# A change to a kernel

A Trainium2 kernel in raw Bass. Each change is traced through the code before it is run; then its result is given, and at the end why.

## The inputs

From the reference program:

~~~python
D_MODEL = 2048
BATCH = 1
SEQ = 256
DEPTH = 2
GRID_W = 64
CTX_LEN = 256
N_MIXERS = 2
EPS = 1e-6
GLA_HEADS = 4
GLA_KEY_DIM = D_MODEL // 2
GLA_VAL_DIM = D_MODEL
GLA_DK = GLA_KEY_DIM // GLA_HEADS
GLA_DV = GLA_VAL_DIM // GLA_HEADS
GLA_GATE_RANK = 16
GLA_GATE_NORM = 16.0
GLA_CHUNK = 64
GLA_IN_DIM = 2 * GLA_KEY_DIM + 2 * GLA_VAL_DIM
DIFF_HEAD_DIM = 128
DIFF_HEADS = D_MODEL // (2 * DIFF_HEAD_DIM)
DIFF_VAL_DIM = 2 * DIFF_HEAD_DIM
DIFF_WIDTH = DIFF_HEADS * DIFF_VAL_DIM
DIFF_IN_DIM = 4 * DIFF_WIDTH
Q_BLOCK = 128
ROPE_BASE = 10000.0
kernel_name = "hybrid_gla_diffattn_prefix_dit"
_drawn_inputs = setup_inputs
def setup_inputs(seed: int = 0) -> dict:
    key = jax.random.key(seed)
    ks = jax.random.split(key, 24)
    n_a = (DEPTH + N_MIXERS - 1) // N_MIXERS
    n_b = DEPTH // N_MIXERS
    nrm = jax.random.normal
    f32 = jnp.float32
    D = D_MODEL
    return {
        "x": nrm(ks[0], (BATCH, SEQ, D), f32),
        "c": nrm(ks[1], (BATCH, D), f32),
        "ctx": nrm(ks[2], (BATCH, CTX_LEN, D), f32),
        "c_ctx": nrm(ks[3], (D,), f32),
        "norm_w": 1.0 + 0.02 * nrm(ks[4], (DEPTH, D), f32),
        "ada_w": nrm(ks[5], (DEPTH, D, 3 * D), f32) * D ** -0.5,
        "ada_b": 0.02 * nrm(ks[6], (DEPTH, 3 * D), f32),
        "gla_w_in": nrm(ks[7], (n_a, D, GLA_IN_DIM), f32) * D ** -0.5,
        "gla_gate_a1": nrm(ks[8], (n_a, 2, D, GLA_GATE_RANK), f32) * D ** -0.5,
        "gla_gate_a2": nrm(ks[9], (n_a, 2, GLA_GATE_RANK, GLA_KEY_DIM), f32) * GLA_GATE_RANK ** -0.5,
        "gla_gate_b": 0.1 * nrm(ks[10], (n_a, 2, GLA_KEY_DIM), f32),
        "gla_gn_w": 1.0 + 0.02 * nrm(ks[11], (n_a, GLA_DV), f32),
        "gla_w_out": nrm(ks[12], (n_a, GLA_VAL_DIM, D), f32) * GLA_VAL_DIM ** -0.5,
        "diff_w_in": nrm(ks[13], (n_b, D, DIFF_IN_DIM), f32) * D ** -0.5,
        "diff_qn_w": 1.0 + 0.02 * nrm(ks[14], (n_b, 2, DIFF_HEAD_DIM), f32),
        "diff_kn_w": 1.0 + 0.02 * nrm(ks[15], (n_b, 2, DIFF_HEAD_DIM), f32),
        "diff_lam": 0.1 * nrm(ks[16], (n_b, 4, DIFF_HEAD_DIM), f32),
        "diff_subln_w": 1.0 + 0.02 * nrm(ks[17], (n_b, DIFF_VAL_DIM), f32),
        "diff_w_out": nrm(ks[18], (n_b, DIFF_WIDTH, D), f32) * DIFF_WIDTH ** -0.5,
    }
def setup_inputs(seed=0):
    import zlib
    import numpy as np
    out = dict(_drawn_inputs(seed))
    spreads = {}
    factors = {'norm_w': 3.164,
     'gla_gn_w': 5.721,
     'diff_qn_w': 8.0,
     'diff_kn_w': 8.0,
     'diff_subln_w': 8.0}
    for name, (base, spread) in spreads.items():
        noise = np.random.default_rng([zlib.crc32(name.encode()), seed]).standard_normal(out[name].shape)
        drawn = base * np.exp(spread * noise) if base else spread * noise
        out[name] = __import__('jax').numpy.asarray(drawn.astype(out[name].dtype))
    for name, factor in factors.items():
        out[name] = (out[name] * factor).astype(out[name].dtype)
    return out
~~~

## The kernel

This version passes the check below. Parts that the changes do not touch are left out, as marked.

~~~python
import math
from contextlib import ExitStack
import numpy as np
import concourse.bass as bass
from concourse import mybir
F32 = mybir.dt.float32
F32R = mybir.dt.float32r
I32 = mybir.dt.int32
ACT = mybir.ActivationFunctionType
ALU = mybir.AluOpType
AX = mybir.AxisListType
P = 128
D = 2048
NT = 4
TOK = NT * P
X0, X1, C0, C1 = range(NT)
NK = D // P
CW = 512
PAIRS = NK // 2
RING = 4
# ... lines 21 to 23 left out
G_HEADS, G_DK, G_DV, G_RANK = 4, 256, 512, 16
G_NORM = 16.0
HALF = 64
A_HEADS, A_D, A_DV = 8, 128, 256
LAMBDA_INIT = 0.8 - 0.6 * math.exp(-0.3)
OUT0 = 3 * G_HEADS
DIFF = OUT0 + 4
OUT1 = DIFF + 2 * A_HEADS
CHUNKS = OUT1 + 4
QUADS = 32
HALF_COLS = D // 2
# ... lines 35 to 37 left out
def weigh_places():
    at_ = []
# ... lines 40 to 61 left out
def weigh_table():
    table = []
    for c, p, n in weigh_places():
        at_ = c * PAIRS + p
# ... lines 66 to 79 left out
GROUPS = ((0, 2, 0, 4), (2, 2, 4, 8), (4, 4, 8, 16), (8, 4, 16, 24), (12, 4, 24, 32))
# ... lines 81 to 96 left out
def seq(c, p):
    if c == OPEN:
        return 4 * (p // 2) + 2 + p % 2
    return 4 * (p // 2) + p % 2 if c == 0 else (c + 1) * PAIRS + p
# ... lines 101 to 113 left out
def out1_pair(s):
    if s < 14:
        return s % 2, s // 2
    if s < 21:
        return 2, s - 14
    if s < 24:
        return s - 21, 7
    return s // 8, s % 8
OUT1_DONE = (22, 23, 24, 32)
OUT1_BANKS = ((0, 1), (2, 3), (4, 7), (0, 1))
# ... lines 124 to 131 left out
class Steps:
    def __init__(self, eng, sem):
        self.eng, self.sem, self.n = eng, sem, 0
    def step(self, ins):
        ins.then_inc(self.sem, 1)
        self.n += 1
    def wait(self):
        self.eng.wait_ge(self.sem, self.n)
def build(nc, io, out):
    with ExitStack() as ctx:
        def sb(name, shape, dt=F32):
            return ctx.enter_context(nc.sbuf_tensor(name, shape, dt))
        def sem(name):
            return ctx.enter_context(nc.semaphore(name))
        hi = sb("acts_hi", [P, NK, TOK], F32R)
        lo = sb("acts_lo", [P, NK, TOK], F32R)
        w_hi = sb("w_hi", [P, RING, 2, CW], F32R)
        w_lo = sb("w_lo", [P, RING, 2, CW], F32R)
# ... lines 150 to 215 left out
        v_hi = nc.alloc_sbuf_tensor_at("v_hi", [P, NT, D], F32R, offset=u_at)[:, :, 3 * CW:D]
# ... lines 217 to 224 left out
        yrow = view(6144, NT, CW)
# ... lines 226 to 246 left out
        gate1 = ada_w[:, 0].rearrange("p j n -> p (j n)")
        ada_acc = ada_w[:, 0].rearrange("p (m b) n -> p m (b n)", m=2)
        ada_tile = ada_w[:, 1].rearrange("p (i b) n -> p i (b n)", i=2)
        bank = [ctx.enter_context(nc.psum_tensor(f"bank{i}", [P, CW], F32)) for i in range(8)]
# ... lines 251 to 255 left out
        raw_in = [sem(f"raw_in{i}") for i in range(RING)]
# ... lines 257 to 276 left out
        w_split = sem("w_split")
        pair_done = sem("pair_done")
        acc_ok = sem("acc_ok")
# ... lines 280 to 310 left out
        gate_dram = nc.dram_tensor("gate_dram", (2, 2, D), F32, kind="Internal").ap()
# ... lines 312 to 318 left out
        qT_hi_ok, qT_ok = sem("qT_hi_ok"), sem("qT_ok")
        s_ok = sem("s_ok")
        max_ok = sem("max_ok")
        p_ok = sem("p_ok")
        a_ok = sem("a_ok")
        at_t = sem("at_t")
        aT_hi_ok, v1_hi_ok = sem("aT_hi_ok"), sem("v1_hi_ok")
        aT_ok = sem("aT_ok")
        pv_ok = sem("pv_ok")
        ut0_t, uT0_ok = sem("ut0_t"), sem("uT0_ok")
        ut_t = sem("ut_t")
        u1T_ok = sem("u1T_ok")
# ... lines 331 to 336 stand in the diff
        CONSTS = 3 * 16 + 5
        @block.sync
        def _(sp):
            sp.sem_inc(w_split, RING)
            sp.sem_inc(pair_done, RING)
            aw0 = io["ada_w"][0].rearrange("(k p) (s n) -> p k s n", p=P, n=D)
            def startup_quad(n):
                slot, _ = startup_slot(n)
                if 4 <= n < 7:
                    sp.wait_ge(ada_used, n - 3)
                elif 7 <= n < 11:
                    sp.wait_ge(xt_ok, NK)
                elif 11 <= n < 13:
                    sp.wait_ge(ada_used, n - 6)
                elif n >= 13:
                    sp.wait_ge(ada_used, n - 5)
                first, count, begin, _ = GROUPS[group_of(n)]
                i, cols = n - begin, slice(first * P, (first + count) * P)
                quad = quad_slot[slot] if count == 4 else quad_slot[slot].rearrange("p j (a n) -> p (j a) n", a=2)
                for k in range(8 // count):
                    sp.dma_start(quad[:, 2 * k:2 * k + 2], aw0[:, 8 // count * i + k, 0:2, cols])\
                        .then_inc(ada_in[slot], 16)
            def modulation_tile(m):
                i, k = m // NK, m % NK
                layer, part = ((0, 2), (1, 0), (1, 1), (1, 2))[i // 2]
                if m < 2:
                    sp.wait_ge(ada_used, QUADS)
                else:
                    sp.wait_ge(weighed, m - 1)
                first = part * D + i % 2 * HALF_COLS
                sp.dma_start(ada_tile[:, m % 2], io["ada_w"][layer][k * P:(k + 1) * P, first:first + HALF_COLS])\
                    .then_inc(tile_in[m % 2], 16)
            def gate_biases(layer):
                for j in range(4):
                    for cond in range(2):
                        sp.dma_start(gate_sums[sum_row(j, cond):sum_row(j, cond) + 1],
                                     io["ada_b"][layer:layer + 1, 2 * D + j * CW:2 * D + (j + 1) * CW])\
                            .then_inc(gate_b_in, 16)
            sp.dma_start(ident[:], io["ident"]).then_inc(ident_in, 16)
            for t in range(NT):
                src = io["x"][0] if t < C0 else io["ctx"][0]
                sp.dma_start(u[:, t, :], src[(t % 2) * P:(t % 2 + 1) * P, :]).then_inc(x_in[t], 16)
                if t == 1:
# ... lines 380 to 383 left out
                    ):
                        sp.dma_start(dst, src).then_inc(vec_in, 16)
            def load_pair(c, p, parts):
                s = seq(c, p) % RING
                sp.wait_ge(w_split, seq(c, p) + 1)
                for dst, src in parts(p, raw[:, s]):
                    sp.dma_start(dst, src).then_inc(raw_in[s], 16)
            def side_by_side(w, first, second, width2=CW // 2):
                n = CW // 2
                def parts(p, slot):
                    return [(slot[:, :, n:n + width2], w[:, 2 * p:2 * p + 2, bass.ds(second, width2)]),
                            (slot[:, :, 0:n], w[:, 2 * p:2 * p + 2, bass.ds(first, n)])]
                return parts
            def one_range(w, first):
                def parts(p, slot):
                    return [(slot, w[:, 2 * p:2 * p + 2, bass.ds(first, CW)])]
                return parts
            def load_chunk(c, parts, following):
                for p in range(PAIRS):
                    if p < RING:
                        if c > 0:
                            load_pair(c, p + RING, parts)
                    elif following is not None:
                        load_pair(c + 1, p - RING, following)
                    for m in range(WEIGHS):
                        if c * PAIRS + p == (6 if m < 2 else WEIGH_AT[m - 2]):
# ... lines 410 to 420 left out
            def gla_head(h, following):
                if h > 0:
                    sp.wait_ge(logit_ok, h * 4)
                else:
                    sp.wait_ge(const_in, CONSTS)
                    gate_biases(0)
                for row in range(0, P, G_RANK):
                    dr = row // (2 * G_RANK) % 2
                    sp.dma_start(a2[row:row + G_RANK],
# ... lines 430 to 437 left out
            def k_and_v(h):
                return side_by_side(wd, h * A_DV + D, h * A_DV + 2 * D)
            def attention_head(h, following):
                c = h * 2 + DIFF
                q_and_g = side_by_side(wd, h * A_DV, h * A_DV + 3 * D)
# ... lines 443 to 447 left out
            for n in range(QUADS):
                startup_quad(n)
                if n in BEHIND:
                    c, p = BEHIND[n]
                    if p == 0:
                        sp.wait_ge(ada_used, 4 if c == 0 else 7)
# ... lines 454 to 459 left out
                out0(j, one_range(wo, (j + 1) * CW))
            out0(3, k_and_v(0))
            sp.wait_ge(gate_out, 8 * 16)
            gate_biases(1)
            for h in range(0, A_HEADS - 1):
                attention_head(h, k_and_v(h + 1))
            def out1(i):
                def parts(p, slot):
                    j, kp = out1_pair(i * PAIRS + p)
                    return [(slot, w1[:, 2 * kp:2 * kp + 2, j * CW:(j + 1) * CW])]
                return parts
            attention_head(A_HEADS - 1, out1(0))
# ... lines 472 to 477 stand in the diff
            pool.memset(d1m[:], 0.0).then_inc(const_in, 1)
            pool.memset(d2m[:], 0.0).then_inc(const_in, 1)
            pool.memset(silu_p[:, :, 2:32], 0.0).then_inc(const_in, 1)
            pool.memset(gate_sums[:], 0.0).then_inc(const_in, 1)
        @block.scalar
        def _(act):
            st = Steps(act, act_step)
            def log_and_exp():
                act.preload_act_table_set("natural_log_exp_and_others")
            def split(c, p):
                s, w = seq(c, p) % RING, width(c)
                act.wait_ge(raw_in[s], landed(c, p))
                act.wait_ge(pair_done, seq(c, p) + 1)
                act.activation(w_hi[:, s, :, 0:w], raw[:, s, :, 0:w], ACT.Copy).then_inc(w_hi_ok, 1)
                for i in BY_ACT:
                    if SUM_OUT[i] == c * PAIRS + p:
# ... lines 494 to 497 left out
            def rsqrt(n, width):
                act.wait_ge(mean_ok, n)
                st.step(act.activation(stat[:, 3, 0:width], stat[:, 1, 0:width], ACT.Ln))
                st.wait()
                act.activation(stat[:, 2, 0:width], stat[:, 3, 0:width], ACT.Exp, scale=-0.5).then_inc(rs_ok, 1)
            def row_squares():
                for t in range(NT):
                    act.wait_ge(x_in[t], 16)
                    act.activation(hi[:, 4 * t:4 * t + 4, :].rearrange("p k n -> p (k n)"), u[:, t, :], ACT.Square,
# ... lines 507 to 518 left out
            act.dma_start(work[0:2 * NK, NT * D:NT * D + P * G_RANK],
# ... lines 520 to 534 left out
            def first_highs(g):
                first, count, _, _ = GROUPS[g]
                for k in range(first, first + count):
                    act.wait_ge(hf_ok, k + 1)
                    act.activation(hi[:, k, :], xT[:, k], ACT.Copy).then_inc(hi_ok, 1)
# ... lines 540 to 564 left out
            def decays(h, n):
                b = bcum[:, n, :]
                act.wait_ge(d_ok, h * 4 + (n + 1))
                st.step(act.activation(k2, q2, ACT.Exp, scale=-1.0 / G_NORM))
# ... lines 569 to 575 left out
                st.wait()
# ... lines 577 to 582 left out
            def high_out0(p):
                for k in (2 * p, 2 * p + 1):
                    act.wait_ge(uT0_ok, k + 1)
                    act.wait_ge(pair_done, seq(OUT0 - 1, p) + (1 + RING))
                    act.activation(hi[:, k, :], uT0[:, k // 4, k % 4], ACT.Copy).then_inc(hi_ok, 1)
            def high_last(i):
                act.wait_ge(ut0_t, 12 + i + 1)
                act.activation(hi[:, 12 + i, :], bank[4 + i % 3][:], ACT.Copy,
                               scale=cols1[:, V_GN + i:V_GN + i + 1]).then_inc(hi_ok, 1)
            def gla_head(h, first):
                c = h * 3
                if not first:
                    splits(c, range(4, 8))
                splits(c + 1, range(0, 1))
                if first:
# ... lines 598 to 606 left out
                for n in range(4):
                    act.wait_ge(logit_out, h * 4 + (n + 1))
                    st.step(act.activation(ln_t[:, n], bcum[:, n], ACT.Abs))
                    st.wait()
                    st.step(act.activation(ln_t[:, n], ln_t[:, n], ACT.Exp, scale=-1.0))
                    st.wait()
# ... lines 613 to 619 left out
                for t in range(NT):
                    if t == NT - 1:
                        act.wait_ge(pair_done, seq(c + 1, PAIRS - 1) + (1 + RING))
                    else:
                        act.wait_ge(acc_ok, h * 9 + (3 + t + 1))
# ... lines 625 to 643 left out
                for t in range(NT):
                    if t == NT - 1:
                        act.wait_ge(pair_done, seq(c + 2, PAIRS - 1) + (1 + RING))
                    else:
                        act.wait_ge(acc_ok, c * 3 + (6 + t + 1))
# ... lines 649 to 660 left out
            def load_residual(j):
                act.wait_ge(acts_ok, NK + 12)
                cols = slice(j * CW, (j + 1) * CW)
                for t in range(NT):
                    src = io["x"][0] if t < C0 else io["ctx"][0]
                    act.dma_start(u[:, t, cols], src[(t % 2) * P:(t % 2 + 1) * P, cols]).then_inc(xres_in, 16)
# ... lines 667 to 677 left out
            def gate1_rows():
                act.wait_ge(gate_out, 12 * 16)
                act.dma_start(gate1, gate_dram[1, 0].partition_broadcast(P)).then_inc(gate1_in, 16)
# ... lines 681 to 698 left out
            def high1(m, k):
                act.wait_ge(x1s_ok[m], k + 1)
                x = slice(m * 2 * P, (m + 1) * 2 * P)
                act.activation(hi[:, k, x], x1T[:, k, x], ACT.Identity, bias=mod[:, 2, k, m:m + 1]).then_inc(hi1_ok[m], 1)
# ... lines 703 to 731 left out
            split(DIFF, 1)
            highs1(0, range(0, 3))
            split(DIFF, 2)
            highs1(0, range(3, 4))
            split(DIFF, 3)
# ... lines 737 to 741 left out
            splits(DIFF, range(4, 6))
            for k in range(8, NK):
                high1(0, k)
                high1(1, k)
                if k in (9, 11):
                    split(DIFF, (k + 3) // 2)
# ... lines 748 to 765 left out
            def values_high(h):
                for i, t in enumerate(kv_order(h)):
                    if i == NT - 1:
                        act.wait_ge(pair_done, seq(h * 2 + DIFF, PAIRS - 1) + (1 + RING))
                    else:
                        act.wait_ge(acc_ok, h * 4 + 3 * DIFF + (i + 1))
                    act.activation(v1_hi[:, t], bank[t][:, A_DV:CW], ACT.Copy).then_inc(v1_hi_ok, 1)
            def high_out1(p):
                for k in (2 * p, 2 * p + 1):
                    if p < 7:
                        act.wait_ge(u1T_ok, p + 1)
                        act.wait_ge(pair_done, seq(OUT1 - 1, p) + (1 + RING))
                    else:
                        act.wait_ge(u1T_ok, A_HEADS)
                    act.activation(hi[:, k, 0:2 * P], uT1[:, k], ACT.Copy).then_inc(hi_ok, 1)
            def rope_rows():
                act.wait_ge(acts1_ok[1], NK)
                for i, name in enumerate(("cos", "sin", "cos", "sin")):
# ... lines 784 to 788 left out
            def attention_head(h, before):
                c = h * 2 + DIFF
# ... lines 791 to 810 left out
                if h == A_HEADS - 1:
# ... lines 812 to 824 left out
            for h in range(1, A_HEADS):
                attention_head(h, True)
                if h == A_HEADS - 2:
# ... lines 828 to 831 left out
            for p in range(4, 7):
                split(OUT1, p)
                high_out1(p)
                if p == 4:
                    keys_high(A_HEADS - 1)
            queries_high(A_HEADS - 1)
            splits(OUT1, range(7, 8))
            splits(OUT1 + 1, range(0, 2))
            softmax(A_HEADS - 1, range(0, 2))
            splits(OUT1 + 1, range(2, 3))
            softmax(A_HEADS - 1, range(2, 4))
            splits(OUT1 + 1, range(3, 7))
            weights_high(A_HEADS - 1)
            splits(OUT1 + 1, range(7, 8))
            splits(OUT1 + 2, range(0, 1))
            rsqrt(A_HEADS * 3 + BATCH, 2)
            splits(OUT1 + 2, range(1, 5))
            high_out1(7)
            splits(OUT1 + 2, range(5, 8))
            def store(j):
                act.wait_ge(y_ok, j * 2 + 2)
                for t in range(2):
                    act.dma_start(out[0][t * P:(t + 1) * P, bass.ds(j * CW, CW)], yrow[:, 2 * (j % 2) + t]).then_inc(y_out[j % 2], 16)
            splits(OUT1 + 3, range(4))
            store(0)
            store(1)
# ... lines 858 to 866 stand in the diff
                for n in range(from_, to):
                    slot, _ = startup_slot(n)
                    g = group_of(n)
                    _, count, begin, end = GROUPS[g]
                    i, per = n - begin, 8 // count
                    pe.wait_ge(ada_in[slot], quad_landed(n))
                    if i == 0 and g == 1:
                        pe.wait_ge(lam_e, 1)
                    elif i == 0 and g >= 2:
                        pe.wait_ge(ada_taken, g - 1)
                    quad = quad_slot[slot] if count == 4 else quad_slot[slot].rearrange("p j (a n) -> p (j a) n", a=2)
                    for k in range(per):
                        for m in range(2):
                            row = 32 * (2 * (k % 2) + m)
                            last = pe.matmul(bank[6 + g % 2][row:row + 32, 0:count * P], silu_p[:, per * i + k, :],
                                             quad[:, 2 * k + m, :], start=(i == 0 and k < 2),
                                             stop=(n == end - 1 and k >= per - 2), skip_group_check=True)
                    last.then_inc(ada_used, 1)
            def startup_sum(g):
                pe.wait_ge(row_ok, g + 1)
                for n in range(GROUPS[g][1]):
                    last = pe.matmul(bank[6 + g % 2][:, 4 * n:4 * n + 4], ada_rows[:, n * P:(n + 1) * P], sel[:, 0:4],
                                     start=(n == 0), stop=True, skip_group_check=True)
                last.then_inc(mod_sum, 1)
            def half_sums(i):
                pe.wait_ge(weighed, NK * (i + 1))
                pe.wait_ge(half_out, i)
                pe.wait_ge(u_ok, NT * min(SUM_AT[i] // PAIRS // 3, G_HEADS))
# ... lines 895 to 898 left out
                for m in range(2 if i < 2 * GATE1 else 1):
                    for b in range(2):
                        row = 32 * (2 * m + b)
                        last = pe.matmul(bank[7][row:row + 32, :], sel[:, 13 - i % 2:45 - i % 2],
                                         ada_acc[:, m, b * CW:(b + 1) * CW], start=True, stop=True,
                                         skip_group_check=True)
                last.then_inc(half_sum, 1)
            def column_sum(sums):
                pe.wait_ge(half_out, 2 * sums + 2)
                pe.wait_ge(u_ok, NT * G_HEADS)
                for n in range(4):
                    last = pe.matmul(bank[7][:, 8 * n:8 * n + 8], ada_rows[:, n * P:(n + 1) * P], sel[:, 4:12],
                                     start=(n == 0), stop=True, skip_group_check=True)
                last.then_inc(mod_sum, 1)
            def background(c, p):
                at_ = c * PAIRS + p
                for i in range(HALVES):
                    if SUM_AT[i] == at_:
                        half_sums(i)
                if at_ in COLUMNS_AT:
                    column_sum(COLUMNS_AT[at_])
            ALL = tuple((t, t) for t in range(NT))
            def project_pair(c, p, tiles, rows_stationary, frees=None, acts=None, halves=range(2), more=False, parts=()):
                s = seq(c, p) % RING
                pe.wait_ge(w_split, seq(c, p) + (1 + RING))
                for j in halves:
# ... lines 925 to 928 left out
                    k, wh, wl = 2 * p + j, w_hi[:, s, j], w_lo[:, s, j]
                    for t, b in tiles:
                        if k == 0 and frees is not None:
                            pe.wait_ge(freed[b], frees(b))
                        x = slice(t * P, (t + 1) * P)
                        if rows_stationary:
                            ops = ((hi[:, k, x], wl), (hi[:, k, x], wh), (lo[:, k, x], wh))
                        else:
                            ops = ((wl[:, x], hi[:, k, :]), (wh[:, x], hi[:, k, :]), (wh[:, x], lo[:, k, :]))
                        for i, (a, w) in enumerate(ops):
                            last = pe.matmul(bank[b][:], a, w, start=(k == 0 and i == 0),
                                             stop=(k == NK - 1 and i == 2))
                        if k == NK - 1 and (more or (t, b) != tiles[-1]):
                            last.then_inc(acc_ok, 2 if len(tiles) == 3 and t == 1 else 1)
                    if j == 1 and not more:
                        last.then_inc(pair_done, 1)
            def project(c, frees, rows_stationary, tiles=ALL, acts=None, after=None, within=None):
                for p in range(PAIRS):
# ... lines 947 to 996 left out
            def later_keys(g, i):
# ... lines 998 to 1002 left out
                for p in (2 * g, 2 * g + 1):
                    s = seq(OPEN, p) % RING
                    pe.wait_ge(w_split, seq(OPEN, p) + (1 + RING))
                    for j in range(2):
                        k, wh, wl = 2 * p + j, w_hi[:, s, j, x], w_lo[:, s, j, x]
# ... lines 1008 to 1080 left out
            def gate_logits(h):
# ... lines 1082 to 1086 left out
                pe.wait_ge(half_out, sum(at_ < (3 * h + 1) * PAIRS for at_ in SUM_AT))
                pe.wait_ge(u_ok, h * NT)
                for n in range(4):
                    first = 2 * G_RANK * (2 * (n % 2) + 1 - n // 2)
# ... lines 1091 to 1095 left out
            DIAG = {X0: (6, 0), X1: (6, 384), C0: (4, 256), C1: (5, 384)}
            def tok(v, t, n=P, at_=0):
                return v[:, t * P + at_:t * P + at_ + n]
            def unit_scores(h, n):
                pe.wait_ge(til_ok, h * 4 + (n + 1))
                if n == 0:
                    pe.wait_ge(half_out, sum(at_ < (3 * h + 1) * PAIRS + 5 for at_ in SUM_AT))
                back, first = n < 2, n == 0
# ... lines 1104 to 1111 left out
                for t in range(NT):
                    b, at_ = DIAG[t]
# ... lines 1114 to 1131 left out
            def head_outputs(h):
                pe.wait_ge(v_split, h + 1)
                pe.wait_ge(d2_ok, h + 1)
                pe.wait_ge(half_out, sum(at_ < (3 * h + 3) * PAIRS for at_ in SUM_AT))
# ... lines 1136 to 1218 left out
            def last_out0():
                c = OUT0 + 3
                for p in range(RING):
# ... lines 1222 to 1225 left out
                for p in range(RING, PAIRS):
# ... lines 1227 to 1230 left out
                for p in range(RING, PAIRS):
# ... lines 1232 to 1239 left out
            def first_keys():
                def frees(b):
                    return kv_freed(0, b)
                for p in range(RING - 1):
                    project_pair(DIFF, p, ALL[0:2], True, frees, more=True, parts=(0,))
                    if p == 2:
                        late_transposes(1)
                project_pair(DIFF, 3, ALL[0:2], True, more=True, parts=(0,), halves=range(1))
                norm_row(1)
                project_pair(DIFF, 3, ALL[0:2], True, more=True, parts=(0,), halves=range(1, 2))
                for p in range(RING):
                    project_pair(DIFF, p, ALL[2:4], True, frees, parts=(1,))
                for p in range(RING, PAIRS):
                    project_pair(DIFF, p, ALL, True, parts=(0, 1))
# ... lines 1254 to 1268 left out
            def attention_scores(h):
                pe.wait_ge(qT_ok, h + 1)
                pe.wait_ge(kT_ok, h * 2 + 2)
                pe.wait_ge(half_out, sum(at_ < (DIFF + 2 * h + 2) * PAIRS + 2 for at_ in SUM_AT))
# ... lines 1273 to 1278 left out
            def weight_transposes(h):
                pe.wait_ge(a_ok, h * 2 + 2)
                for b in range(2):
                    for kt in (2 * b, 2 * b + 1):
                        for t in range(2):
                            at_ = (kt % 2) * 256 + t * P
                            last = pe.transpose(bank[4 + b][:, at_:at_ + P], probs[:, t, 0, kt * P:(kt + 1) * P], ident[:])
                    last.then_inc(at_t, 1)
            def attention_outputs(h):
                pe.wait_ge(aT_ok, h * 2 + 2)
                for t in range(2):
                    for kt in range(NT):
                        o, x = bank[6][:, t * A_DV:(t + 1) * A_DV], slice(kt % 2 * 2 * P + t * P, kt % 2 * 2 * P + (t + 1) * P)
# ... lines 1292 to 1303 left out
            def attention_head(h, behind):
                c = h * 2 + DIFF
# ... lines 1306 to 1315 left out
            for h in range(1, A_HEADS):
                attention_head(h, {0: key_transposes, 1: query_transposes, 2: attention_scores,
                                   5: weight_transposes, 6: attention_outputs})
            def output_pair(s):
                j, kp = out1_pair(s)
                c, p = OUT1 + s // PAIRS, s % PAIRS
                pe.wait_ge(w_split, seq(c, p) + (1 + RING))
                for e in range(2):
                    k, wh, wl = 2 * kp + e, w_hi[:, p % RING, e], w_lo[:, p % RING, e]
                    if j < 2:
                        pe.wait_ge(acts_ok, 2 * NK + k + 1)
                    for t in range(2):
                        b = OUT1_BANKS[j][t]
                        if k == 0 and j != 2:
                            pe.wait_ge(freed[b], BANKS1 + j // 2)
                        x = slice(t * P, (t + 1) * P)
                        for i, (a, w) in enumerate(((hi[:, k, x], wl), (hi[:, k, x], wh), (lo[:, k, x], wh))):
                            last = pe.matmul(bank[b][:], a, w, start=(k == 0 and i == 0), stop=(k == NK - 1 and i == 2))
# ... lines 1334 to 1345 stand in the diff
            def complete(n, c, t, tiles=NT):
                if t == tiles - 1:
                    dve.wait_ge(pair_done, seq(c, PAIRS - 1) + (1 + RING))
                else:
                    dve.wait_ge(acc_ok, n + (3 if tiles == 3 and t == 1 else t + 1))
            def low(c, p):
                s, w = seq(c, p) % RING, width(c)
                dve.wait_ge(w_hi_ok, seq(c, p) + 1)
                dve.tensor_tensor(w_lo[:, s, :, 0:w], raw[:, s, :, 0:w], w_hi[:, s, :, 0:w].bitcast(F32), ALU.subtract)\
                    .then_inc(w_split, 1)
                at_ = c * PAIRS + p
                for i in range(HALVES):
                    if SUM_OUT[i] == at_ and i not in BY_ACT and i != LAST_HALF:
                        add_half(i)
                for m in range(WEIGHS):
                    if WEIGH_AT[m] == at_:
                        weigh(m)
            def weigh(m):
# ... lines 1364 to 1371 left out
                for cond in range(2 if i < 2 * GATE1 else 1):
# ... lines 1373 to 1375 left out
                    else:
                        last = dve.scalar_tensor_tensor(acc, ada_tile[:, m % 2], by, acc, ALU.mult, ALU.add)
                last.then_inc(weighed, 1)
            def add_half(i):
                dve.wait_ge(half_sum, i + 1)
                if 2 * SHIFT1 <= i < 2 * GATE1:
                    dve.wait_ge(half_out, i)
                    dve.tensor_tensor(ada_rows[:], ada_rows[:], bank[7][:], ALU.add).then_inc(half_out, 1)
                else:
                    dve.wait_ge(gate_b_in, 8 * 16 * (1 if i < 2 else 2))
                    rows = slice(0, P if i < 2 else P // 2)
                    dve.tensor_tensor(gate_sums[rows], gate_sums[rows], bank[7][rows], ALU.add).then_inc(half_out, 1)
# ... lines 1388 to 1390 left out
            def newton(width, done=None):
                v, r, s = (stat[:, i, 0:width] for i in (1, 2, 3))
                st.step(dve.tensor_tensor(s, r, r, ALU.mult))
                st.wait()
                st.step(dve.tensor_tensor(s, s, v, ALU.mult))
                st.wait()
                st.step(dve.tensor_scalar(s, s, -0.5, 1.5, ALU.mult, ALU.add))
                st.wait()
# ... lines 1399 to 1402 left out
                else:
                    st.step(refined)
                    st.wait()
            def mean_squares(width, count):
                dve.tensor_scalar(stat[:, 1, 0:width], stat[:, 0, 0:width], 1.0 / count, EPS, ALU.mult, ALU.add)\
# ... lines 1408 to 1419 left out
            st.step(dve.tensor_scalar(cols1[:, V_SUB:V_SUB + 2], cols1[:, V_SUB:V_SUB + 2], 1.0 - LAMBDA_INIT,
                                      None, ALU.mult))
            def take_group(g):
                first, count, _, _ = GROUPS[g]
                dve.wait_ge(mod_sum, g + 1)
                tiles = slice(first, first + count)
                dve.tensor_tensor(mod[:, 0:2, tiles],
                                  bank[6 + g % 2][:, 0:4 * count].rearrange("p (n s m) -> p s n m", s=2, m=2),
                                  cols2[:, 0:2 * NK].rearrange("p (s k) -> p s k", s=2)[:, :, tiles].unsqueeze(3)
                                  .broadcast_to([P, 2, count, 2]), ALU.add).then_inc(ada_taken, 1)
            def take_columns(sums, s):
                dve.wait_ge(mod_sum, STARTS + sums)
                dve.tensor_tensor(mod[:, s - 1].rearrange("p (j n) m -> p j n m", j=4),
                                  bank[7][:, 0:32].rearrange("p (n j m) -> p j n m", j=4, m=2),
                                  cols2[:, s * NK:(s + 1) * NK].rearrange("p (j n) -> p j n", j=4).unsqueeze(3)
                                  .broadcast_to([P, 4, 4, 2]), ALU.add).then_inc(ada_taken, 1)
            def scale_columns(layer, taken):
# ... lines 1437 to 1439 left out
                st.step(dve.scalar_tensor_tensor(s, s, 1.0, w, ALU.add, ALU.mult))
                st.wait()
            def modulated(layer):
                def emit(k, dst, src):
                    for m in range(2):
                        x = slice(m * 2 * P, (m + 1) * 2 * P)
                        last = dve.tensor_scalar(dst[:, x], src[:, x], mod[:, 2 * layer + 1, k, m:m + 1],
                                                 mod[:, 2 * layer, k, m:m + 1], ALU.mult, ALU.add)
# ... lines 1448 to 1453 left out
            def first_remainder(k):
                dve.wait_ge(hi_ok, k + 1)
                dve.tensor_tensor(lo[:, k, :], xT[:, k], hi[:, k, :].bitcast(F32), ALU.subtract).then_inc(acts_ok, 1)
            def first_group(g):
                first, count, _, _ = GROUPS[g]
                last = first + count - 1
                take_group(g)
                dve.wait_ge(ada_taken, g + 1)
                s = mod[:, 1, first:last + 1]
                w = cols1[:, V_NORM + first:V_NORM + last + 1].unsqueeze(2).broadcast_to([P, count, 2])
                st.step(dve.scalar_tensor_tensor(s, s, 1.0, w, ALU.add, ALU.mult))
                st.wait()
                emit = modulated(0)
                for k in range(first, last + 1):
                    dve.wait_ge(xr_ok, k + 1)
                    emit(k, xT[:, k], xT[:, k]).then_inc(hf_ok, 1)
                    if k > first:
                        first_remainder(k - 1)
                first_remainder(last)
            def keys_partly(g, i):
                if i < OPEN_TILES - 1:
                    dve.wait_ge(open_t, 2 * g + i + 1)
                else:
                    dve.wait_ge(pair_done, seq(OPEN, 2 * g + 1) + (1 + RING))
# ... lines 1478 to 1501 left out
            st.wait()
# ... lines 1503 to 1538 left out
            def unit_tildes(h, n, between):
# ... lines 1540 to 1560 left out
                st.wait()
# ... lines 1562 to 1565 left out
                st.wait()
                dve.tensor_scalar(qA, qB, g_tot[:, between:between + 1], None, ALU.mult).then_inc(til_ok, 1)
            DIAG = {X0: (2, 0), X1: (2, 384), C0: (0, 256), C1: (1, 384)}
# ... lines 1569 to 1576 left out
            def low_last(i):
                dve.wait_ge(hi_ok, NK + 12 + i + 1)
                dve.scalar_tensor_tensor(lo[:, 12 + i, :], bank[4 + i % 3][:], cols1[:, V_GN + i:V_GN + i + 1],
                                         hi[:, 12 + i, :].bitcast(F32), ALU.mult, ALU.subtract).then_inc(acts_ok, 1)
            def gla_head(h, first):
# ... lines 1582 to 1602 left out
                for n in range(4):
# ... lines 1604 to 1606 left out
                    dve.tensor_scalar(bcum[:, n], bank[4 + n][:], bias, None, ALU.add).then_inc(logit_out, 1)
                for n in range(4):
                    dve.wait_ge(ln_ok, h * 4 + (n + 1))
                    st.step(dve.scalar_tensor_tensor(ln_t[:, n], bcum[:, n], 0.0, ln_t[:, n], ALU.min, ALU.subtract))
                    st.wait()
# ... lines 1612 to 1619 left out
                st.wait()
# ... lines 1621 to 1656 left out
                st.wait()
# ... lines 1658 to 1681 left out
            def after_layer0(j):
# ... lines 1683 to 1693 left out
                for t in range(NT):
                    x1 = u[:, t, bass.ds(j * CW, CW)]
                    dve.wait_ge(freed[t], c + 1)
                    dve.tensor_tensor(x1, y_part[:, t], x1, ALU.add).then_inc(x1_ok, 1)
# ... lines 1698 to 1700 left out
            def last_tiles(m):
# ... lines 1702 to 1706 left out
                for t in (2 * m, 2 * m + 1):
# ... lines 1708 to 1710 left out
                    dve.tensor_tensor(x1, y, x1, ALU.add).then_inc(x1_ok, 1)
            def norm1(m):
                dve.wait_ge(sq_ok, NT + NT * G_HEADS + 3 * NT + 2 * m + 2)
                st.step(dve.tensor_reduce(stat[:, 0, 0:2], x1_sq[:, 2 * m:2 * m + 2], AX.X, ALU.add))
                st.wait()
# ... lines 1716 to 1724 left out
            def remainder1(m, k):
                dve.wait_ge(hi1_ok[m], k + 1)
                x = slice(m * 2 * P, (m + 1) * 2 * P)
                dve.scalar_tensor_tensor(lo[:, k, x], x1T[:, k, x], mod[:, 2, k, m:m + 1],
                                         hi[:, k, x].bitcast(F32), ALU.add, ALU.subtract).then_inc(acts1_ok[m], 1)
# ... lines 1730 to 1780 left out
            def rotate(n, tmp, i, normed_into, between):
# ... lines 1782 to 1785 left out
                st.wait()
                return dve.tensor_tensor(normed_into, a, b, ALU.add)
            def squares(dst, src, groups):
                st.step(dve.tensor_tensor(dst, src, src, ALU.mult))
                st.wait()
                st.step(dve.tensor_reduce(stat[:, 0, 0:groups],
                                          flat(dst).rearrange("p (g d) -> p g d", g=groups), AX.X, ALU.add))
                st.wait()
            BATCH = G_HEADS + 3
            def keys(h):
# ... lines 1796 to 1813 left out
                st.wait()
# ... lines 1815 to 1830 left out
            def queries(h):
# ... lines 1832 to 1855 left out
                st.step(last)
                st.wait()
# ... lines 1858 to 1867 left out
            def maxima(h):
                for i in range(4):
                    dve.wait_ge(s_ok, h * 4 + (i + 1))
                    st.step(dve.tensor_reduce(smx[:, 3, i:i + 1], bank[4 + i][:], AX.X, ALU.max))
                    st.wait()
                    dve.tensor_scalar(smx[:, 0, i:i + 1], smx[:, 3, i:i + 1], -(A_D ** -0.5), None, ALU.mult)\
                        .then_inc(max_ok, 1)
            def weights(h, t):
                s0, s1 = smx[:, 2, 2 * t:2 * t + 1], smx[:, 2, 2 * t + 1:2 * t + 2]
                dve.wait_ge(p_ok, h * 4 + (2 * t + 2))
                st.step(dve.reciprocal(smx[:, 2, 2 * t:2 * t + 2], smx[:, 1, 2 * t:2 * t + 2]))
                st.wait()
                st.step(dve.tensor_tensor(s1, s1, lam[:, 3:4], ALU.mult))
                st.wait()
                st.step(dve.tensor_scalar(probs[:, t, 1], probs[:, t, 1], s1, None, ALU.mult))
                st.wait()
# ... lines 1884 to 1890 left out
            def gated(h):
                dve.wait_ge(pv_ok, h + 1)
                st.step(dve.tensor_copy(flat(o1), bank[6][:]))
                st.wait()
# ... lines 1895 to 1900 left out
            def attend(h):
                c = h * 2 + (DIFF + 2)
# ... lines 1903 to 1915 left out
            lows(DIFF + 1, range(0, 3))
            keys(0)
            queries(0)
            for h in range(1, A_HEADS):
# ... lines 1920 to 1922 left out
            last_head = A_HEADS - 1
# ... lines 1924 to 1949 left out
            def result(j):
                if j >= 2:
                    dve.wait_ge(y_out[j % 2], 32)
                for t in range(2):
                    y, b = yrow[:, 2 * (j % 2) + t], OUT1_BANKS[j][t]
                    if t == 0:
                        dve.wait_ge(acc_ok, j + (3 * DIFF + 4 * A_HEADS + 1))
                    else:
                        dve.wait_ge(pair_done, seq(OUT1, OUT1_DONE[j]) + RING)
                    gated_y = dve.tensor_tensor(y, bank[b][:], gate1[:, j * CW:(j + 1) * CW], ALU.mult)
                    if j == 2:
                        st.step(gated_y)
                        st.wait()
                    else:
                        gated_y.then_inc(freed[b], 1)
                        dve.wait_ge(freed[b], BANKS1 + j // 2 + 1)
                    dve.tensor_tensor(y, y, u[:, t, j * CW:(j + 1) * CW], ALU.add).then_inc(y_ok, 1)
            lows(OUT1 + 3, range(0, 1))
            dve.wait_ge(gate1_in, 16)
            result(0)
            low(OUT1 + 3, 1)
            result(1)
# ... lines 1972 to 1978 stand in the diff
def constants():
    n = 2 * P
    row = np.repeat(np.arange(n // GRID_W), GRID_W).astype(np.float32)
    col = np.tile(np.arange(GRID_W), n // GRID_W).astype(np.float32)
    half = A_D // 2
    freq = (np.float32(ROPE_BASE) ** (-np.arange(0, half, 2, dtype=np.float32) / np.float32(half))).astype(np.float32)
    ang = np.concatenate([row[:, None] * freq] * 2 + [col[:, None] * freq] * 2, axis=1)
    sign = np.tile(np.repeat(np.float32([-1, 1]), A_D // 4), 2)
    j, i = np.arange(P)[:, None], np.arange(P)[None, :]
    part, row = np.arange(P) // 32, np.arange(P)[:, None] % 32
    two = row == np.arange(4)[None, :] % 2
    j_of, m_of = np.arange(8)[None, :] // 2, np.arange(8)[None, :] % 2
# ... lines 1991 to 2000 left out
def kernel(**inputs):
# ... lines 2002 to 2009 left out
    out = nc.dram_tensor("result", (1, 2 * P, D), F32, kind="ExternalOutput").ap()
    build(nc, io, out)
    return run_bass_kernel_spmd(nc, [arrays], core_ids=[0]).results[0]["result"]
~~~

## The check

Each version is built for the chip and then run in the instruction-level simulator with its race detector on. The run must end, and the outputs must be finite and agree with the reference within bounds. A version can fail by a data race, a semaphore race, a deadlock, NaN or inf, wrong values, a read of memory that it has not written, or a refusal by the build. The simulator fills memory that was never written with NaN and refuses most reads of bytes that still belong to an earlier tile. The race detector takes semaphore waits and drains, with what follows from them, as order. Queue order serves between TensorE's matmuls and transposes, except in the row-tile case below; on another engine it does not order a compute instruction's write after an earlier compute instruction's read, whatever the distance. It also counts as data races, when nothing orders them, two engines on one PSUM bank and 32-partition quadrant, reads included; two matmuls from different row tiles of one tiling mode into one bank and quadrant; and two Pool instructions in which different Q7 cores both read or both write the same 16 partitions, the cores being counted from each operand's start partition. A wait on an engine's compute instruction covers its earlier compute instructions. Most reads of SBUF or PSUM bytes last written under another tensor's name are refused, padding included.

## Change 1, to the kernel above

~~~diff
--- before.py
+++ after.py
@@ -331,6 +331,7 @@
         lam_t, lam_pr_ok, lam_e, lam_ok = sem("lam_t"), sem("lam_pr_ok"), sem("lam_e"), sem("lam_ok")
         y_ok = sem("y_ok")
         y_out = [sem(f"y_out{i}") for i in range(2)]
+        last_half = sem("last_half")
         dve_step = sem("dve_step")
         act_step = sem("act_step")
         block = ctx.enter_context(nc.Block())
@@ -472,6 +473,8 @@
             for i in range(3):
                 load_chunk(i + OUT1, out1(i), out1(i + 1))
             load_chunk(CHUNKS - 1, out1(3), None)
+            sp.wait_ge(y_ok, 3 * 2 + 2)
+            sp.dma_start(out[0][P:2 * P, 3 * CW:7 * CW // 2], yrow[:, 3, 0:CW // 2]).then_inc(y_out[1], 16)
         @block.gpsimd
         def _(pool):
             pool.memset(ones[:], 1.0).then_inc(const_in, 1)
@@ -858,9 +861,12 @@
             splits(OUT1 + 3, range(4, 6))
             store(2)
             splits(OUT1 + 3, range(6, 8))
-            store(3)
+            act.wait_ge(y_ok, 3 * 2 + 1)
+            act.dma_start(out[0][0:P, 3 * CW:D], yrow[:, 2]).then_inc(y_out[1], 16)
+            act.wait_ge(y_ok, 3 * 2 + 3)
+            act.dma_start(out[0][P:2 * P, 7 * CW // 2:D], yrow[:, 3, CW // 2:CW]).then_inc(y_out[1], 16)
             for i in range(2):
-                act.wait_ge(y_out[i], 4 * 16)
+                act.wait_ge(y_out[i], 4 * 16 + 16 * i)
         @block.tensor
         def _(pe):
             def startup_quads(from_, to):
@@ -1334,12 +1340,29 @@
                         if k == NK - 1 and t == 0:
                             last.then_inc(acc_ok, 1)
                 last.then_inc(pair_done, 1)
+            def last_output_pair():
+                s = 4 * PAIRS - 1
+                j, kp = out1_pair(s)
+                p = s % PAIRS
+                pe.wait_ge(w_split, seq(CHUNKS - 1, p) + (1 + RING))
+                for t, cols in ((0, slice(0, CW)), (1, slice(0, CW // 2)), (1, slice(CW // 2, CW))):
+                    x, out_ = slice(t * P, (t + 1) * P), bank[OUT1_BANKS[j][t]][:, cols]
+                    for e in range(2):
+                        k, wh, wl = 2 * kp + e, w_hi[:, p % RING, e, cols], w_lo[:, p % RING, e, cols]
+                        for i, (a, w) in enumerate(((hi[:, k, x], wl), (hi[:, k, x], wh), (lo[:, k, x], wh))):
+                            last = pe.matmul(out_, a, w, start=False, stop=(e == 1 and i == 2),
+                                             skip_group_check=(cols.start > 0))
+                    if t == 0:
+                        last.then_inc(acc_ok, 1)
+                    else:
+                        last.then_inc(last_half, 1)
             behind_last = {1: key_transposes, 3: query_transposes, 5: attention_scores, 10: weight_transposes,
                            12: attention_outputs, 16: output_transposes}
-            for s in range(4 * PAIRS):
+            for s in range(4 * PAIRS - 1):
                 output_pair(s)
                 if s in behind_last:
                     behind_last[s](A_HEADS - 1)
+            last_output_pair()
         @block.vector
         def _(dve):
             st = Steps(dve, dve_step)
@@ -1972,7 +1995,19 @@
             low(OUT1 + 3, 2)
             result(2)
             lows(OUT1 + 3, range(3, 8))
-            result(3)
+            def last_result():
+                j = 3
+                dve.wait_ge(y_out[j % 2], 32)
+                dve.wait_ge(acc_ok, j + (3 * DIFF + 4 * A_HEADS + 1))
+                for n, (t, first, cols) in enumerate(((0, 0, CW), (1, 0, CW // 2), (1, CW // 2, CW // 2))):
+                    y = yrow[:, 2 * (j % 2) + t, first:first + cols]
+                    at_ = slice(j * CW + first, j * CW + first + cols)
+                    if n > 0:
+                        dve.wait_ge(last_half, n)
+                    st.step(dve.tensor_tensor(y, bank[OUT1_BANKS[j][t]][:, first:first + cols], gate1[:, at_], ALU.mult))
+                    st.wait()
+                    dve.tensor_tensor(y, y, u[:, t, at_], ALU.add).then_inc(y_ok, 1)
+            last_result()
 INPUTS = ("x", "c", "ctx", "c_ctx", "norm_w", "ada_w", "ada_b", "gla_w_in", "gla_gate_a1", "gla_gate_a2",
           "gla_gate_b", "gla_gn_w", "gla_w_out", "diff_w_in", "diff_qn_w", "diff_kn_w", "diff_lam",
           "diff_subln_w", "diff_w_out")
~~~

### Trace

1. The hunks, in order.
- Hunk 1 adds semaphore `last_half`.
- Hunk 2: SP waits `y_ok` >= 8, stores `yrow[:, 3, 0:256]` to rows 128:256, columns 1536:1792, and increments `y_out[1]`.
- Hunk 3: `store(3)` becomes two ACT DMAs, `yrow[:, 2]` after `y_ok` >= 7 and `yrow[:, 3, 256:512]` after `y_ok` >= 9. The final waits become 64 and 80.
- Hunk 4: `last_output_pair` replaces `output_pair(31)` with three matmul groups: tile 0 whole, tile 1 columns 0:256, tile 1 columns 256:512. It increments `acc_ok` once, `last_half` twice and `pair_done` never.
- Hunk 5: `last_result` replaces `result(3)` with three multiply-add pieces reading the PSUM banks, `gate1` and `u`, writing `yrow`, incrementing `y_ok`.

2. Indices in `last_output_pair`. s = 4·8 − 1 = 31. `out1_pair(31)` returns (31 // 8, 31 % 8) = (3, 7), so j = 3, kp = 7, p = 7, ring slot 7 % 4 = 3, k = 14 and 15. `OUT1_BANKS[3]` is (0, 1): tile 0 goes to `bank[0]`, both halves of tile 1 to `bank[1]`. `CHUNKS - 1` = OUT1 + 3, so the `w_split` wait equals the one in `output_pair(31)`. The dropped `acts_ok` wait applied to j < 2 and the dropped `freed` wait to k == 0; neither holds for s = 31.

3. Accumulation. The j = 3 groups open at s = 24 (kp = 0, k = 0) with `start=True` over `bank[0][:]` and `bank[1][:]`. Between s = 24 and s = 31 `behind_last` has no key (its largest is 16), so no later first matmul clears those banks. The Trainium skill, page "PSUM — Partial Sum Buffer", states that a matmul without the first flag adds where the written-bit is set, and that the last flag changes nothing on the chip. The `stop=True` on the first half therefore leaves columns 256:512 accumulating. Shapes: stationary `hi[:, k, x]` is [128, 128], moving `w_hi[:, 3, e, cols]` is [128, 256], output [128, 256] fp32 inside one bank. The second half carries `skip_group_check=True`; the first half, a narrower output in an open group, does not. How the check treats that is not printed, and the verdict does not rest on it.

4. The missing `pair_done` increment. Who waits for the last value? `result(3)` did, with `seq(OUT1, 32) + RING`, and it is removed. `result(2)` waits `seq(OUT1, 24) + RING`, the count after s = 23. `split(OUT1 + 3, 7)` waits `seq + 1`, which with the RING preset means the pair four places earlier, s = 27. No printed wait needs the increment of s = 31, so no hang comes from it.

5. `acc_ok`. Tile 0 reaches k == 15 at s = 21 (j = 0), 22 (j = 1), 23 (j = 2), giving base + 1, + 2, + 3, with base = 3·DIFF + 4·A_HEADS = 48 + 32 = 80. The new increment after tile 0's sixth matmul gives 84. `last_result` waits 3 + 81 = 84. The counts agree.

6. `y_ok`. `result(0)`, `result(1)` and `result(2)` add 2 each, matching `store(j)`'s wait of 2j + 2, so the value is 6 beforehand. `last_result` brings 7 (n = 0, `yrow[:, 2]`), 8 (n = 1, `yrow[:, 3, 0:256]`) and 9 (n = 2, `yrow[:, 3, 256:512]`). All come from DVE in its queue order. ACT waits 7, SP waits 8, ACT waits 9: each DMA reads the piece its value names. The destinations are rows 0:128 columns 1536:2048, rows 128:256 columns 1536:1792, and rows 128:256 columns 1792:2048, disjoint and together covering what `store(3)` wrote.

7. `y_out`. `y_out[0]` gets 32 from `store(0)` and 32 from `store(2)`: 64, as waited. `y_out[1]` gets 32 from `store(1)` and three new DMAs of 16: 80, as waited for i = 1. Can the new DMAs fill DVE's wait for 32? They issue only after `y_ok` >= 7, which DVE gives after passing `dve.wait_ge(y_out[j % 2], 32)`. Only `store(1)` can meet it, and that wait also orders the overwrite of `yrow[:, 2]` and `yrow[:, 3]` after `store(1)` read them. The wait for 80 is the full total over both queues.

8. DVE neighbours. In each piece the multiply writes `y`, `st.step` and `st.wait` follow, then the add reads and rewrites `y`. The three `y` slices are disjoint. The multiply has one PSUM input and one SBUF input with an SBUF output, which is legal. `gate1` is covered by the kept `dve.wait_ge(gate1_in, 16)`. The `freed[0]` and `freed[1]` increments of `result(3)` go away with its own waits on them; PE's printed `freed` waits in `output_pair` reach only `BANKS1 + 1`, supplied by `result(0)`.

9. Banks, piece n = 0. After `acc_ok` = 84 DVE reads `bank[0]` while PE runs the tile 1 groups in `bank[1]`. These are different banks, and PE writes `bank[0]` no more.

10. Banks, piece n = 1. DVE waits `last_half` >= 1, given by the sixth matmul of the group on `bank[1][:, 0:256]`, then reads `bank[1][:, 0:256]` on all 128 partitions. What holds PE's next group, on `bank[1][:, 256:512]`? The loop goes from `last.then_inc(last_half, 1)` straight to the next six matmuls. The only `pe.wait_ge` in the function is the `w_split` wait above the loop. DVE's read is ordered after the first group but not after the second, since `last_half` >= 2 is waited only at n = 2. The second group is not ordered after the read either, since PE waits on nothing from DVE between the two groups. The columns are disjoint, but each `bank[i]` is one [128, 512] fp32 tensor, 2 KiB a partition, and both accesses cover all four quadrants. The same PSUM page states that a TensorE write and a VectorE read on one bank and quadrant collide even at different addresses, and that the guard must be by bank and quadrant. The check counts such a pair as a data race.

11. Piece n = 2 waits `last_half` >= 2, after all PE work, and reads `bank[1][:, 256:512]` with no other engine on the bank. `last_half` has one incrementing engine, and values 1 and 2 each name one matmul.

12. Weighing. Semaphore counts, DMA ranges and accumulation close in steps 2 to 9 and 11. One fault remains: DVE's multiply reading `bank[1][:, 0:256]` and PE's six matmuls into `bank[1][:, 256:512]` have no order on any schedule. The group check of step 3 would come earlier but is only a possibility that no printed line shows. The forecast is a PSUM bank conflict reported as a data race at the end of the kernel.

Verdict before the run: it fails with a data race (chance of passing: 5 in 100).

### Result

The version failed with a data race.

~~~text
PsumBankConflict: PSUM bank conflict (core 0): DVE READ(bank1) and the earlier PE WRITE(bank1) both use PSUM bank 1, partitions 0-31, and nothing orders them: the earlier instruction is PE instruction #7120 and engine DVE is only synchronized with PE instructions through #7114.
Prior Instruction I-11314 :  PE Matmult out=[dt.float32@bank1_set+256:[[512, 128], [1, 256]]] in=[dt.float32r@w_hi_set+3840:[[4096, 128], [1, 256]], dt.float32r@acts_lo_set+7808:[[8192, 128], [1, 128]]] start_tensor_calc=False stop_tensor_calc=True tile_size=(128, 128) tile_position=(0, 0)  update:S[last_half]++1
Current Instruction I-14610 : DVE TensorTensor wait:S[last_half]>=1 out=[dt.float32@work_set+7680:[[10752, 128], [1, 256]]] in=[dt.float32@bank1_set:[[512, 128], [1, 256]], dt.float32@ada_w_set+1536:[[4096, 128], [1, 256]]] op=AluOpType.mult  update:S[dve_step]++1
~~~

## Trying a fix

Step 10 found this fault: PE #7120 is the last matmul into `bank1_set+256`, and DVE's `S[last_half]>=1` covers PE only through #7114. The second group must wait for DVE's read; `y_ok` >= 8 supplies that and keeps three pieces and their stores.

~~~diff
--- before.py
+++ after.py
@@ -1347,4 +1347,6 @@
                 pe.wait_ge(w_split, seq(CHUNKS - 1, p) + (1 + RING))
                 for t, cols in ((0, slice(0, CW)), (1, slice(0, CW // 2)), (1, slice(CW // 2, CW))):
+                    if cols.start > 0:
+                        pe.wait_ge(y_ok, 3 * 2 + 2)
                     x, out_ = slice(t * P, (t + 1) * P), bank[OUT1_BANKS[j][t]][:, cols]
                     for e in range(2):
~~~

`y_ok` reaches 8 with the n = 1 add, which follows the `bank[1]` multiply, so PE's second group starts after that read. A cycle is the new risk, but that add needs only `last_half` >= 1, `acc_ok` = 84 and `store(1)`, all independent of the second group. PE's second group gives up overlap with this piece and with piece n = 0 before it, while SP's store may still run beside the second group. What remains open is a check on the half-closed accumulation group that the conflict hid. Chance of passing: 90 in 100.

The patched version passed the check.

The pass confirms that holding PE's second group until `y_ok` >= 8 ends the conflict, and that nothing hidden behind it fails the check; the patched version was not run on a chip. It cures the fault and gives up the overlap of DVE's n = 1 piece with that group. Waiting for the add orders a little more than the read needs. "The second group must wait for DVE's read" is too strong: delaying the n = 1 read until `last_half` >= 2 would also order the pair.

## Why change 1 failed

The deciding rule is in the Trainium skill, page "PSUM — Partial Sum Buffer": two engines may not use one bank and 32-partition quadrant at once, even at disjoint columns. In the starting kernel, `result(3)` read `bank[1]` only after its `pair_done` wait, given by the pair's last matmul.

By that page a chip would raise a collision error and could return wrong data to the reader when the accesses overlap.

The trace in hindsight. The forecast was right, and step 10 decided it. The pass settles the doubt of steps 3 and 12: the patched version keeps the narrower group without `skip_group_check`, and it built and ran to the end. Steps 4 and 8 covered only printed waits on `pair_done` and `freed`, and step 5 took the base of 80 from the wait constant in `result`. The patched version also omits those increments and keeps that wait, so its pass bears them out in the simulator. The trace named no second fault, and the pass showed none.

To carry over. When a matmul output is split by columns so that another engine can start reading early, check whether the pieces share a PSUM bank and quadrant. If they do, the reader must wait for the last TensorE write to that bank and quadrant, not only for its own columns, or the later TensorE writes must wait for the reader.
